# A change to a kernel

A Trainium2 kernel in raw Bass for eight cores. Each change is traced through the code before it is run; then its result is given, and at the end why.

## The inputs

From the reference program:

~~~python
D_MODEL = 1024
BATCH = 8
SEQ = 4096
DEPTH = 1
MLSTM_HEADS = 4
MLSTM_DIM = D_MODEL
MLSTM_HEAD_DIM = MLSTM_DIM // MLSTM_HEADS
MLSTM_CHUNK = 64
CONV_WIDTH = 3
SGU_DIM = D_MODEL
SGU_GROUPS = 8
SGU_GROUP_DIM = SGU_DIM // SGU_GROUPS
SGU_CHUNK = 128
FF_DIM = 4 * D_MODEL
N_BRANCH = 2
N_GATE_ROWS = 4
F_BIAS_LO = 3.0
F_BIAS_HI = 6.0
EPS = 1e-6
IN_SIZES = (2 * MLSTM_DIM, MLSTM_DIM, MLSTM_DIM, SGU_DIM, SGU_DIM, N_BRANCH * D_MODEL, N_GATE_ROWS * MLSTM_HEADS)
D_IN = 2 * MLSTM_DIM + MLSTM_DIM + MLSTM_DIM + SGU_DIM + SGU_DIM + N_BRANCH * D_MODEL + N_GATE_ROWS * MLSTM_HEADS
kernel_name = 'hybrid_mlstm_sgu_block'
def setup_inputs(seed: int = 0) -> dict:
    key = jax.random.key(seed)
    ks = jax.random.split(key, 20)
    D = D_MODEL
    H = MLSTM_HEADS
    nrm = jax.random.normal
    f32 = jnp.float32
    x = nrm(ks[0], (BATCH, SEQ, D), f32)
    c = nrm(ks[1], (BATCH, D), f32)
    w_ada = nrm(ks[2], (DEPTH, D, 6 * D), f32) * (0.5 * D ** -0.5)
    b_ada = 0.01 * nrm(ks[3], (DEPTH, 6 * D), f32)
    norm1_g = 1.0 + 0.01 * nrm(ks[4], (DEPTH, D), f32)
    norm2_g = 1.0 + 0.01 * nrm(ks[5], (DEPTH, D), f32)
    w_in = nrm(ks[6], (DEPTH, D, D_IN), f32) * D ** -0.5
    f_lin = jnp.linspace(F_BIAS_LO, F_BIAS_HI, H, dtype=f32)
    zeros_h = jnp.zeros((H,), f32)
    b_if = jnp.stack([zeros_h, f_lin, zeros_h, f_lin])[None] + 0.1 * nrm(ks[7], (DEPTH, N_GATE_ROWS, H), f32)
    conv_w = nrm(ks[8], (DEPTH, CONV_WIDTH, 2 * MLSTM_DIM), f32) * CONV_WIDTH ** -0.5
    conv_b = 0.01 * nrm(ks[9], (DEPTH, 2 * MLSTM_DIM), f32)
    mh_g = 1.0 + 0.01 * nrm(ks[10], (DEPTH, MLSTM_DIM), f32)
    ln_v_g = 1.0 + 0.01 * nrm(ks[11], (DEPTH, SGU_DIM), f32)
    ln_v_b = 0.01 * nrm(ks[12], (DEPTH, SGU_DIM), f32)
    w_s = nrm(ks[13], (DEPTH, SGU_GROUPS, SGU_CHUNK, SGU_CHUNK), f32) * SGU_CHUNK ** -0.5
    b_s = 1.0 + 0.1 * nrm(ks[14], (DEPTH, SGU_GROUPS, SGU_CHUNK), f32)
    w_out = nrm(ks[15], (DEPTH, D, D), f32) * D ** -0.5
    w1 = nrm(ks[16], (DEPTH, D, FF_DIM), f32) * D ** -0.5
    w2 = nrm(ks[17], (DEPTH, FF_DIM, D), f32) * FF_DIM ** -0.5
    normf_g = 1.0 + 0.01 * nrm(ks[18], (D,), f32)
    return {'x': x, 'c': c, 'w_ada': w_ada, 'b_ada': b_ada, 'norm1_g': norm1_g, 'norm2_g': norm2_g,
            'w_in': w_in, 'b_if': b_if, 'conv_w': conv_w, 'conv_b': conv_b, 'mh_g': mh_g,
            'ln_v_g': ln_v_g, 'ln_v_b': ln_v_b, 'w_s': w_s, 'b_s': b_s, 'w_out': w_out,
            'w1': w1, 'w2': w2, 'normf_g': normf_g}
~~~

## The kernel

This version passes the check below. Parts that the changes do not touch are left out, as marked.

~~~python
import numpy as np
import ml_dtypes
from contextlib import ExitStack
import concourse.bass as bass
import concourse.mybir as mybir
from concourse.bass_utils import run_bass_kernel_spmd
F32 = mybir.dt.float32
BF16 = mybir.dt.bfloat16
ALU = mybir.AluOpType
AF = mybir.ActivationFunctionType
D = 1024
S = 4096
NT = 32
DIN = 8208
EPS = 1e-6
ARENA_WORDS = 52992
ENGS = ["pe", "act", "dve", "pool", "sp"]
class Res:
    __slots__ = ("name", "lw", "rd")
    def __init__(self, name):
        self.name = name
        self.lw = None
        self.rd = []
class DSem:
    __slots__ = ("handle", "n", "last")
    def __init__(self, handle):
        self.handle = handle
        self.n = 0
        self.last = None
class Op:
    __slots__ = ("eng", "fn", "deps", "gid", "seg", "signal", "dsem", "dval", "count", "occ", "lat",
                 "pos", "fin", "nrem", "succ", "rdy", "waits", "is_bar", "line", "soft", "_excl", "rank")
SYNC_LAT = 0.35
class Sched:
    def __init__(self):
        self.all = []
        self.res = {}
        self.seg = 0
        self.by_rank = set()
        self.lead = 0
    def R(self, *key):
        r = self.res.get(key)
        if r is None:
            r = Res(key)
            self.res[key] = r
        return r
    def op(self, eng, fn, reads=(), writes=(), dsem=None, occ=0.3, lat=None):
        o = Op()
        o.eng = eng
        o.fn = fn
        o.gid = len(self.all)
        o.rank = o.gid - self.lead
        o.seg = self.seg
        o.signal = False
        o.dsem = dsem
        o.dval = 0
        o.count = 0
        o.occ = occ
        o.lat = occ if lat is None else lat
        o.is_bar = False
        import sys as _sys
        f_ = _sys._getframe(1)
        while f_.f_code.co_name != "build_program" and f_.f_back is not None and f_.f_code.co_name not in ("chunk_pair", "prep_part", "p2_proj", "ffn1"):
            f_ = f_.f_back
        o.line = f_.f_lineno
        deps = {}
        soft = set()
        hard = set()
        def add(d, is_soft=False):
            if d is not None and d.seg == o.seg:
                deps[d.gid] = d
                (soft if is_soft else hard).add(d.gid)
        excl = [r for r in reads if r.name[0] == "bank" and r not in writes]
        if excl:
            reads = [r for r in reads if r.name[0] != "bank"]
        for r in reads:
            add(r.lw)
        for w in writes:
            add(w.lw)
            for rr in w.rd:
                add(rr)
        for w in excl:
            lw = w.lw
            if lw is not None:
                add(lw, is_soft=(lw.eng == eng and w in getattr(lw, "_excl", ())))
            for rr in w.rd:
                add(rr)
        o._excl = excl
        writes = list(writes) + excl
        if dsem is not None:
            add(dsem.last, is_soft=True)
            dsem.n += 1
            o.dval = 16 * dsem.n
            dsem.last = o
        o.soft = soft - hard
        o.deps = list(deps.values())
        for r in reads:
            if r.rd and r.rd[-1].seg != o.seg:
                r.rd = []
            r.rd.append(o)
        for w in writes:
            w.lw = o
            w.rd = []
        self.all.append(o)
        return o
    def barrier(self):
        self.seg += 1
    def schedule(self):
        import heapq
        nseg = self.seg + 1
        segs = [[] for _ in range(nseg)]
        for o in self.all:
            segs[o.seg].append(o)
        order = {e: [] for e in ENGS}
        for si, ops in enumerate(segs):
            for o in ops:
                o.succ = []
                o.nrem = len(o.deps)
                o.rdy = 0.0
            for o in ops:
                for d in o.deps:
                    d.succ.append(o)
            urgent = si in self.by_rank
            ready = {e: [] for e in ENGS}
# ... lines 125 to 179 left out
        for e in ENGS:
            seen = {}
            for o in order[e]:
# ... lines 183 to 197 left out
                for key, (val, d) in need.items():
                    seen[key] = val
                    if d.dsem is None:
                        d.signal = True
                    o.waits.append(d)
        for e in ENGS:
            c = 0
# ... lines 205 to 209 left out
def build_program(debug=False, stop_after=99):
    nc = bass.Bass("TRN2", target_bir_lowering=False)
    SCH = Sched()
    R = SCH.R
    def din(name, shape, dt=F32):
        return nc.dram_tensor(name, list(shape), dt, kind="ExternalInput").ap()
    x = din("x", [S, D])
    c_b = din("c_b", [128, 8])
    w_ada = din("w_ada", [D, 6 * D])
    b_ada = din("b_ada", [1, 6 * D])
    n1gb = din("n1gb", [128, D])
    n2gp = din("n2gp", [128, 8])
    w_in = din("w_in", [D, DIN])
    bifb = din("bifb", [128, 512])
    cwp = din("cwp", [128, 48])
    cbp = din("cbp", [128, 16])
    mhgb = din("mhgb", [128, D])
    lngb = din("lngb", [128, D])
    lnbb = din("lnbb", [128, D])
    wsT = din("wsT", [128, 1024])
    bsp = din("bsp", [128, 8])
# ... lines 231 to 234 left out
    cmask = din("cmask", [128, 640])
    identb = din("identb", [128, 128], BF16)
    out = nc.dram_tensor("out", [S, D], F32, kind="ExternalOutput").ap()
    sk = "ExternalOutput" if debug else "Internal"
    mod_d = nc.dram_tensor("mod_d", [6 * D], F32, kind=sk).ap()
    mix_d = nc.dram_tensor("mix_d", [S, D], BF16, kind=sk).ap()
    hf_d = [nc.dram_tensor(f"hf{j}_d", [S, 256], F32, kind=sk).ap() for j in range(2)]
    wq_d = [nc.dram_tensor(f"wq{j}_d", [128, 8, 768], BF16, kind=sk).ap() for j in range(4)]
    wg_d = [nc.dram_tensor(f"wg{j}_d", [128, 8, 512], BF16, kind=sk).ap() for j in range(4)]
    mixa_d = nc.dram_tensor("mixa_d", [S, D], BF16, kind=sk).ap()
    x1_d = nc.dram_tensor("x1_d", [S, D], F32, kind=sk).ap()
    es = ExitStack()
    with es:
        arena = es.enter_context(nc.sbuf_tensor("arena", [128, ARENA_WORDS], F32))
        ps_all = es.enter_context(nc.psum_tensor("ps", [128, 4096], F32))[:, :]
        banks = [ps_all[:, i * 512:(i + 1) * 512] for i in range(8)]
        esem = {e: es.enter_context(nc.semaphore(f"sem_{e}")) for e in ENGS}
        nsem = [0]
        def new_dsem():
            nsem[0] += 1
            return DSem(es.enter_context(nc.semaphore(f"dsem{nsem[0]}")))
        ptr = [0]
        def alloc(shape, dt=F32):
            n = 1
            for s_ in shape[1:]:
                n *= s_
            nb = n * (4 if dt == F32 else 2)
            nb = (nb + 31) // 32 * 32
            off = ptr[0]
            ptr[0] += nb
            assert (ptr[0] <= top[0] or off >= top[0]) and ptr[0] <= ARENA_WORDS * 4, ("arena overflow", ptr[0], top[0])
            ap = arena[:, off // 4:(off + nb) // 4]
            if dt != F32:
                ap = ap.bitcast(dt)
            ap = ap[:, 0:n]
            if len(shape) == 3:
                ap = ap.rearrange("p (a b) -> p a b", a=shape[1], b=shape[2])
            return ap
        top = [ARENA_WORDS * 4]
        def alloc_top(shape, dt=F32):
            n = 1
            for s_ in shape[1:]:
                n *= s_
            nb = (n * (4 if dt == F32 else 2) + 31) // 32 * 32
            top[0] -= nb
            save = ptr[0]
            ptr[0] = top[0]
            ap = alloc(shape, dt)
            ptr[0] = save
            return ap
        def bank_bf(i):
            return banks[i][:, :].bitcast(BF16)
        def PB(i):
            return R("bank", i)
        def nfree(ap):
            n = 1
            for s_ in ap.shape[1:]:
                n *= s_
            return n
        def E(eng, fn, reads=(), writes=(), occ=0.3):
            return SCH.op(eng, fn, reads, writes, occ=occ)
        def DMA(q, o_ap, i_ap, reads, writes, sem, **kw):
            if q == "pool":
                sem = new_dsem()
            nbytes = nfree(o_ap) * o_ap.shape[0] * (4 if o_ap.dtype == F32 else 2)
            return SCH.op(q, lambda e, o_ap=o_ap, i_ap=i_ap, kw=kw: e.dma_start(out=o_ap, in_=i_ap, **kw),
                          reads, writes, dsem=sem, occ=0.4 if q == "sp" else 1.5, lat=3.0 + nbytes / (200e3 if q == 'sp' else 120e3))
        def MMG(items, reads, writes):
            def fn(e, items=items):
                ins = None
                for (o_, l_, r_, st, sp) in items:
                    ins = e.matmul(o_, l_, r_, start=st, stop=sp)
                return ins
            t = 0.0
            for (o_, l_, r_, st, sp) in items:
                t += max(64, nfree(r_)) * 0.000417 * (4 if l_.dtype == F32 else 1) + 0.0025
            return SCH.op("pe", fn, reads, writes, occ=t, lat=t + 0.15)
        def TRG(items, reads, writes):
            def fn(e, items=items):
                ins = None
                for (o_, i_) in items:
                    ins = e.transpose(o_, i_, ident)
                return ins
            t = 0.065 * len(items)
            return SCH.op("pe", fn, reads, writes, occ=t, lat=t + 0.15)
        def ACTF(o_, i_, func, reads, writes, eng="act", **kw):
            t = 0.17 + nfree(o_) * 0.000833 + (0.19 if "accum_out" in kw else 0.0)
            t += 0.093 * sum(not isinstance(kw.get(n_, 1.0), float) for n_ in ("scale", "bias"))
            return SCH.op("act", lambda e, o_=o_, i_=i_, func=func, kw=kw: e.activation(o_, i_, func, **kw),
                          reads, writes, occ=t)
        def vcost(eng, o_):
            if eng == "dve":
                return 0.16 if nfree(o_) < 16 else 0.18 + nfree(o_) * 0.00104
            return 0.15 + nfree(o_) * 0.0022
        def TS(eng, o_, i_, s1, s2, op0, op1, reads, writes):
            t = vcost(eng, o_) if eng == "dve" else 0.2 + nfree(o_) * 0.0012
            if op1 is None:
                return E(eng, lambda e, o_=o_, i_=i_: e.tensor_scalar(o_, i_, s1, None, op0), reads, writes, t)
            return E(eng, lambda e, o_=o_, i_=i_: e.tensor_scalar(o_, i_, s1, s2, op0, op1), reads, writes, t)
        def TT(eng, o_, a_, b_, op, reads, writes):
            return E(eng, lambda e, o_=o_, a_=a_, b_=b_, op=op: e.tensor_tensor(o_, a_, b_, op), reads, writes,
                     0.6 if op == ALU.pow else vcost(eng, o_))
        def STT(o_, a_, sc, b_, op0, op1, reads, writes):
            return E("dve", lambda e, o_=o_, a_=a_, sc=sc, b_=b_, op0=op0, op1=op1:
                     e.scalar_tensor_tensor(o_, a_, sc, b_, op0, op1), reads, writes, vcost("dve", o_))
        def RSTD(ve_ap, out_ap, r_in, r_out):
            return TT("pool", out_ap, ve_ap, neghalf[:, 0:1], ALU.pow, [r_in, RC], [r_out])
        csem = new_dsem()
        RC = R("consts")
        ident = alloc([128, 128], BF16)
        cm = alloc([128, 640])
        maskF = cm[:, 0:128]
        maskB = cm[:, 128:256]
        ones = cm[:, 256:384]
        maskFq = cm[:, 384:512]
        maskBq = cm[:, 512:640]
        neghalf = alloc([128, 8])
        cB = alloc([128, 8])
        bifs = alloc([128, 512])
        cws = alloc([128, 48])
        cbs = alloc([128, 16])
        bss = alloc([128, 8])
        n2gs = alloc([128, 8])
        for (dst, src) in [(ident, identb), (cm, cmask), (cB, c_b), (bifs, bifb), (cws, cwp), (cbs, cbp),
                           (bss, bsp), (n2gs, n2gp)]:
            DMA("sp", dst, src, [], [RC], csem)
        E("pool", lambda e: e.memset(neghalf, -0.5), [], [RC])
        hT = alloc([128, 8, S], BF16)
        base_persist = ptr[0]
        def RH(i):
            return R("hT", i)
        cact = alloc([128, 8])
        csig = alloc([128, 8])
        bada_s = alloc([1, 6 * D])
        NW0 = 4
        rowb = [alloc([1, 512]) for _ in range(NW0)]
        wst = [alloc([128, 8, 512]) for _ in range(NW0)]
        wst_sem = [new_dsem() for _ in range(NW0)]
        row_sem = [new_dsem() for _ in range(NW0)]
        DMA("sp", bada_s[0:1, :], b_ada[0:1, :], [], [RC], csem)
        ACTF(cact, cB, AF.Silu, [RC], [R("cact")])
        RMOD = R("mod_d")
        for nb in range(12):
            b = nb % NW0
            DMA("sp", wst[b], w_ada[:, nb * 512:(nb + 1) * 512].rearrange("(kc p) n -> p kc n", p=128),
                [], [R("wst", b)], wst_sem[b])
            MMG([(banks[b][0:1, 0:512], cact[:, kc:kc + 1], wst[b][:, kc, :], kc == 0, kc == 7) for kc in range(8)],
                [R("cact"), R("wst", b)], [PB(b)])
            TT("dve", rowb[b][0:1, :], banks[b][0:1, 0:512], bada_s[0:1, nb * 512:(nb + 1) * 512], ALU.add,
               [PB(b), RC], [R("rowb", b)])
            DMA("sp", mod_d[nb * 512:(nb + 1) * 512].rearrange("(o n) -> o n", o=1), rowb[b][0:1, :],
                [R("rowb", b)], [RMOD], row_sem[b])
        SCH.barrier()
        ptr[0] = base_persist
        wsgu = alloc([128, 8, 3072], BF16)
        wsgu_sem = new_dsem()
        RW = R("lnc")
        RWs = [R("wsgu", 0), R("wsgu", 1)]
        wss = alloc([128, 8, 128], BF16)
        def p2_weight_loads(after):
            DMA("pool", wsgu[:, :, 0:2048], w_in[:, 4096:6144].rearrange("(kc p) n -> p kc n", p=128), after, [RWs[0]], None)
            DMA("pool", wsgu[:, :, 2048:3072], w_in[:, 7168:8192].rearrange("(kc p) n -> p kc n", p=128), after, [RWs[1]], None)
            DMA("pool", wss, wsT.rearrange("p (g q) -> p g q", g=8), after, [R("wss")], None)
        lgs = alloc([128, D])
        lbs = alloc([128, D])
        DMA("sp", lgs, lngb, [], [RW], wsgu_sem)
        DMA("sp", lbs, lnbb, [], [RW], wsgu_sem)
        base_p2w = ptr[0]
        A1b = alloc([128, D])
        B1b = alloc([128, D])
        tln = alloc([128, D])
        n1s = tln
        p1sem = new_dsem()
        DMA("sp", n1s, n1gb, [], [R("p1c")], p1sem)
        DMA("sp", A1b, mod_d[1024:2048].partition_broadcast(128), [RMOD], [R("p1c")], p1sem)
        DMA("sp", B1b, mod_d[0:1024].partition_broadcast(128), [RMOD], [R("p1c")], p1sem)
        STT(A1b, A1b, 1.0, n1s, ALU.add, ALU.mult, [R("p1c")], [R("A1b")])
        NXB = 2
        xb = [alloc([128, D]) for _ in range(NXB)]
        xsem = [new_dsem() for _ in range(NXB)]
        junk = alloc([128, D], BF16)
        ss = alloc([128, 64])
        t1 = [alloc([128, D])]
        xh = [alloc([128, D], BF16)] * 2
        def phase1_tile(i):
            k3, k2 = i % NXB, i % 2
            DMA("sp", xb[k3], x[i * 128:(i + 1) * 128, :], [], [R("xb", k3)], xsem[k3])
            ACTF(junk, xb[k3], AF.Square, [R("xb", k3)], [R("junk"), R("ss", i)], accum_out=ss[:, i:i + 1])
            TS("dve", ss[:, 32 + i:33 + i], ss[:, i:i + 1], 1.0 / D, EPS, ALU.mult, ALU.add, [R("ss", i)], [R("ve", i)])
            RSTD(ss[:, 32 + i:33 + i], ss[:, i:i + 1], R("ve", i), R("rs", i))
            STT(t1[0], xb[k3], ss[:, i:i + 1], A1b, ALU.mult, ALU.mult, [R("xb", k3), R("rs", i), R("A1b")], [R("t1", 0)])
            TT("dve", xh[k2], t1[0], B1b, ALU.add, [R("t1", 0), R("p1c")], [R("xh", 0)])
            TRG([(bank_bf(7)[:, kc * 128:(kc + 1) * 128], xh[k2][:, kc * 128:(kc + 1) * 128]) for kc in range(8)],
                [R("xh", 0), RC], [PB(7)])
            ACTF(hT[:, :, i * 128:(i + 1) * 128], bank_bf(7).rearrange("p (a b) -> p a b", a=8, b=128), AF.Copy,
                 [PB(7)], [RH(i)])
        wg = alloc_top([128, 8, 16], BF16)
        DMA("pool", wg, w_in[:, 8192:8208].rearrange("(kc p) n -> p kc n", p=128), [], [R("wg")], None)
        precast = []
        for h in range(4):
            for j, c0 in enumerate((0, 1024, 2048)):
                precast.append((wq_d[h][:, :, j * 256:(j + 1) * 256], c0 + h * 256, R("wq_d", h, j)))
        for h in range(4):
            for j, c0 in enumerate((3072, 6144)):
                precast.append((wg_d[h][:, :, j * 256:(j + 1) * 256], c0 + h * 256, R("wg_d", h, j)))
        def cast_weights(i):
            if 8 <= i < 8 + len(precast):
                dst, c0, rr = precast[i - 8]
                DMA("pool", dst, w_in[:, c0:c0 + 256].rearrange("(kc p) n -> p kc n", p=128), [R("ss", i)], [rr], None)
        sg = [alloc([128, D])]
        gu = [alloc([128, D]) for _ in range(2)]
        gv = [alloc([128, D]) for _ in range(2)]
        vn = [alloc([128, D], BF16)] * 2
        yb = alloc([128, D])
        mxb = [alloc([128, D], BF16)] * 2
        mxb_sem = [new_dsem()] * 2
        st2 = alloc([128, 32 * 16])
        def RM(i):
            return R("mix_d", i)
        def p2_proj(i):
            for g in range(6):
                MMG([(banks[g][:, 0:512], hT[:, kc, i * 128:(i + 1) * 128], wsgu[:, kc, g * 512:(g + 1) * 512],
                      kc == 0, kc == 7) for kc in range(8)], [RH(i)] + RWs, [PB(g)])
        phase1_tile(0)
        phase1_tile(1)
        p2_weight_loads([R("ss", 1)])
        p2_proj(0)
        for i in range(NT):
            k = i % 2
            sb = i * 16
            if i + 2 < NT:
                phase1_tile(i + 2)
                cast_weights(i + 2)
            def act_u():
                for hh in range(2):
                    cs = slice(hh * 512, (hh + 1) * 512)
                    ACTF(gu[k][:, cs], banks[hh][:, :], AF.Gelu, [PB(hh)], [R("gu", k, hh)])
            def act_v():
                for hh in range(2):
                    cs = slice(hh * 512, (hh + 1) * 512)
                    ACTF(gv[k][:, cs], banks[2 + hh][:, :], AF.Gelu, [PB(2 + hh)], [R("gv", k, hh)])
                    E("dve", lambda e, o_=st2[:, sb + hh * 6:sb + hh * 6 + 6], i_=gv[k][:, cs]: e.bn_stats(o_, i_),
                      [R("gv", k, hh)], [R("st2", i, hh)])
            def act_m():
                for hh in range(2):
                    cs = slice(hh * 512, (hh + 1) * 512)
                    ACTF(sg[0][:, cs], banks[4 + hh][:, :], AF.Sigmoid, [PB(4 + hh)], [R("sg", 0, hh)])
            if i % 2 == 0:
                act_u(); act_v(); act_m()
            else:
                act_m(); act_v(); act_u()
            if i + 1 < NT:
                p2_proj(i + 1)
            E("dve", lambda e, o_=st2[:, sb + 12:sb + 14], i_=st2[:, sb:sb + 12]: e.bn_aggr(o_, i_),
              [R("st2", i, 0), R("st2", i, 1)], [R("mv", i)])
            TS("dve", st2[:, sb + 14:sb + 15], st2[:, sb + 13:sb + 14], EPS, None, ALU.add, None,
               [R("mv", i)], [R("ve2", i)])
            RSTD(st2[:, sb + 14:sb + 15], st2[:, sb + 15:sb + 16], R("ve2", i), R("rs2", i))
            STT(tln, gv[k], st2[:, sb + 12:sb + 13], lgs, ALU.subtract, ALU.mult,
                [R("gv", k, 0), R("gv", k, 1), R("mv", i), RW], [R("tln")])
            STT(vn[k], tln, st2[:, sb + 15:sb + 16], lbs, ALU.mult, ALU.add, [R("tln"), R("rs2", i), RW], [R("vn", 0)])
            for rnd in range(2):
                bk = 6
                MMG([(banks[bk][:, (g8 % 4) * 128:(g8 % 4 + 1) * 128], wss[:, g8, :], vn[k][:, g8 * 128:(g8 + 1) * 128],
                      True, True) for g8 in range(4 * rnd, 4 * rnd + 4)], [R("vn", 0), R("wss")], [PB(bk)])
                for g8 in range(4 * rnd, 4 * rnd + 4):
                    gs = slice(g8 * 128, (g8 + 1) * 128)
                    STT(yb[:, gs], banks[bk][:, (g8 % 4) * 128:(g8 % 4 + 1) * 128], bss[:, g8:g8 + 1], gu[k][:, gs],
                        ALU.add, ALU.mult, [PB(bk), RC, R("gu", k, g8 // 4)], [R("yb", g8)])
            TT("pool", mxb[k], yb, sg[0], ALU.mult,
               [R("yb", g8) for g8 in range(8)] + [R("sg", 0, 0), R("sg", 0, 1)], [R("mxb", 0)])
            DMA("sp", mix_d[i * 128:(i + 1) * 128, :], mxb[k], [R("mxb", 0)], [RM(i)], mxb_sem[k])
        SCH.barrier()
        ptr[0] = base_persist
        if stop_after <= 2:
            return finish(nc, SCH, esem, None)
        gsc = {nm: alloc([128, 128]) for nm in ["uF", "sF", "uB", "sB"]}
        wvi = alloc([128, 256])
        base_heads = ptr[0]
        G = alloc([128, 32, 16])
        SPf = alloc([128, 128])
        SPb = alloc([128, 128])
        tmpe = alloc([128, 128])
        RG = R("gates")
        for i in range(NT):
            MMG([(banks[0][:, i * 16:(i + 1) * 16], hT[:, kc, i * 128:(i + 1) * 128], wg[:, kc, :], kc == 0, kc == 7)
                 for kc in range(8)], [RH(i), R("wg")], [PB(0)])
        TT("dve", G.rearrange("p a b -> p (a b)"), banks[0][:, :], bifs, ALU.add, [PB(0), RC], [RG])
        for (SPx, c0, key) in [(SPf, 4, "SPf"), (SPb, 12, "SPb")]:
            ACTF(tmpe.rearrange("p (a b) -> p a b", a=32, b=4), G[:, :, c0:c0 + 4], AF.Exp, [RG], [R("tmpe")], scale=-1.0)
            ACTF(SPx, tmpe, AF.Ln, [R("tmpe")], [R(key)], bias=1.0)
        MMG([(banks[1][:, 0:128], maskF, SPf, True, True)], [R("SPf"), RC], [PB(1)])
        MMG([(banks[1][:, 128:256], maskB, SPb, True, True)], [R("SPb"), RC], [PB(1)])
        MMG([(banks[1][:, 256:384], ones, SPf, True, True)], [R("SPf"), RC], [PB(1)])
        MMG([(banks[1][:, 384:512], ones, SPb, True, True)], [R("SPb"), RC], [PB(1)])
        RGS = R("gsc")
        ACTF(gsc["sF"], banks[1][:, 256:384], AF.Exp, [PB(1)], [RGS], scale=-1.0)
        ACTF(gsc["sB"], banks[1][:, 384:512], AF.Exp, [PB(1)], [RGS], scale=-1.0)
        TT("dve", tmpe.rearrange("p (a b) -> p a b", a=32, b=4), banks[1][:, 0:128].rearrange("p (a b) -> p a b", a=32, b=4),
           G[:, :, 0:4], ALU.add, [PB(1), RG, R("SPf"), R("SPb")], [R("tmpe")])
        ACTF(gsc["uF"], tmpe, AF.Exp, [R("tmpe")], [RGS])
        TT("dve", tmpe.rearrange("p (a b) -> p a b", a=32, b=4), banks[1][:, 128:256].rearrange("p (a b) -> p a b", a=32, b=4),
           G[:, :, 8:12], ALU.add, [PB(1), RG, RGS], [R("tmpe")])
        ACTF(gsc["uB"], tmpe, AF.Exp, [R("tmpe")], [RGS])
        for ci, nm in enumerate(["F", "B"]):
# ... lines 540 to 546 left out
        ptr[0] = base_heads
        NS = 10
# ... lines 549 to 573 left out
        NSM = 8
        sml = alloc([128, NSM * 8])
        E("pool", lambda e: e.memset(halo, 0.0), [], [R("halo", c_) for c_ in range(4)])
        def RHF(hh_, i):
            return R("hf_d", hh_ % 2, i)
        def load_qkv(h):
            DMA("sp", wqkv, wq_d[h], [R("wq_d", h, j) for j in range(3)], [R("wqkv")], wqkv_sem)
        def load_og(h):
            DMA("sp", wog, wg_d[h], [R("wg_d", h, j) for j in range(2)], [R("wog")], wog_sem)
            DMA("sp", mhs[h % 2], mhgb[:, h * 256:(h + 1) * 256], [], [R("mhs", h % 2)], mhs_sem[h % 2])
        free_slots = list(range(NS))
        slot_of = {}
        BQ = [0, 1]
        BV, BOG, BN, BD = 2, 3, {"F": 4, "B": 5}, 6
        qctr = [0]
        def conv_w(h, ct):
            return (0 if ct < 2 else 8) + h * 2 + (ct % 2)
# ... lines 591 to 602 left out
        def prep_qk(h, b, ct):
# ... lines 604 to 609 left out
            RA = R("acc", a)
# ... lines 611 to 619 left out
            else:
                ACTF(kTb[b % 2][:, ct - 2, :], ac, AF.Silu, [RA, RC], [R("kT", b % 2, ct - 2)], bias=cbs[:, cti:cti + 1])
        def prep_v(h, b, pr):
            sl = slot_of[(h, b)]
            for j in range(2):
# ... lines 625 to 636 left out
        def prep_s(h, b):
# ... lines 638 to 652 left out
            ACTF(ktS[sl].rearrange("p a b -> p (a b)"), bank_bf(BV), AF.Copy, [PB(BV)], [R("kt", sl)])
        def prep_part(h, b, m):
            if m == 0:
                if b == 0:
# ... lines 657 to 708 left out
        def chunk_pair(hF, iF, hB, iB):
# ... lines 710 to 713 left out
            RSM = R("sml", t % NSM)
            if hF is not None:
                recur("F", hF, iF)
            if hB is not None:
                bsl = slice(iB * 128, (iB + 1) * 128)
                k3 = t % 3
                DMA("sp", hfi[k3], hf_d[hB % 2][bsl, :], [RHF(hB, iB)], [R("hfi", k3)], hfi_sem[k3])
# ... lines 721 to 723 left out
                RT = R("tg", k2)
# ... lines 725 to 749 left out
                DMA("sp", hf_d[hF % 2][fsl, :], hfo[k2], [R("hfo", k2)], [RHF(hF, iF)], hfo_sem[k2])
# ... lines 751 to 759 left out
                DMA("sp", mixa_d[bsl, hB * 256:(hB + 1) * 256], mxo[k2], [R("mxo", k2)], [R("mixa_d", iB, hB)], mxo_sem[k2])
# ... lines 761 to 777 left out
        ptr[0] = 0
        if stop_after <= 3:
            return finish(nc, SCH, esem, None)
        ptr[0] = base_persist - 8 * S * 2
        top[0] = ARENA_WORDS * 4
# ... lines 783 to 787 left out
        RWO = R("wo")
        RWF = R("wf")
# ... lines 790 to 803 left out
        DMA("sp", g1s, mod_d[2048:3072].partition_broadcast(128), [RMOD], [RWO], wosem)
        DMA("sp", g2s, mod_d[5120:6144].partition_broadcast(128), [RMOD], [RWF], wfsem)
        DMA("sp", nfs, nfgb, [], [RWF], wfsem)
        DMA("sp", A2p, mod_d[4096:5120].rearrange("(c p) -> p c", p=128), [RMOD], [RWF], wfsem,
            allow_slow_non_contiguous=True)
        DMA("sp", B2p, mod_d[3072:4096].rearrange("(c p) -> p c", p=128), [RMOD], [RWF], wfsem,
            allow_slow_non_contiguous=True)
# ... lines 811 to 822 left out
        def RX1(i):
            return R("x1_d", i)
# ... lines 825 to 828 left out
            DMA("sp", mxi[k3], mix_d[ts_, :], [RM(i)], [R("mxi", k3)], mxi_sem[k3])
            DMA("sp", xi[k3], x[ts_, :], [], [R("xi", k3)], xi_sem[k3])
            DMA("sp", mai[k3], mixa_d[ts_, :], [R("mixa_d", i, hh_) for hh_ in range(4)], [R("mai", k3)], mai_sem[k3])
# ... lines 832 to 842 left out
            DMA("sp", x1_d[ts_, :], x1o[k], [R("x1o", k)], [RX1(i)], x1o_sem[k])
        SCH.barrier()
        ptr[0] = base_p4
# ... lines 846 to 858 left out
        NG = S // 256
        for g in range(NG):
# ... lines 861 to 865 left out
                DMA("sp", xg[kg][:, s_, :], x1_d[ts_, :], [RX1(i)], [R("xg", kg, s_)], xg_sem[kg][s_])
# ... lines 867 to 877 left out
            rh2 = [R("h2T", kg, 0), R("h2T", kg, 1)]
            def ffn1(ft):
                bk = ft % 3
                MMG([(banks[bk][:, 0:256], w1s[:, kc, ft * 128:(ft + 1) * 128], h2T[kg][:, kc, :], kc == 0, kc == 7)
                     for kc in range(8)], rh2 + RW1, [PB(bk)])
# ... lines 883 to 911 left out
                out_ops.append(DMA("sp", out[ts_, :], tf[s_], [R("tf", s_, 0), R("tf", s_, 1)], [R("out", i)], ob_sem[s_]))
        return finish(nc, SCH, esem, out_ops)
def finish(nc, SCH, esem, out_ops):
    order = SCH.schedule()
    def replay(e, h):
        for o in order[e]:
            for d in o.waits:
                if d.dsem is not None:
                    h.wait_ge(d.dsem.handle, d.dval)
                else:
                    h.wait_ge(esem[d.eng], d.count)
            if o.fn is None:
                if o.signal:
                    h.nop().then_inc(esem[e], 1)
                continue
            ins = o.fn(h)
            if o.dsem is not None:
                ins.then_inc(o.dsem.handle, 16)
            elif o.signal:
                ins.then_inc(esem[e], 1)
    with nc.Block() as block:
        @block.tensor
        def _(h):
            replay("pe", h)
        @block.scalar
        def _(h):
            replay("act", h)
        @block.vector
        def _(h):
            replay("dve", h)
        @block.gpsimd
        def _(h):
            replay("pool", h)
        @block.sync
        def _(h):
            replay("sp", h)
    return nc
def host_inputs(b, x, c, w_ada, b_ada, norm1_g, norm2_g, w_in, b_if, conv_w, conv_b, mh_g,
                ln_v_g, ln_v_b, w_s, b_s, w_out, w1, w2, normf_g):
    f = np.float32
    def bc(v):
        return np.ascontiguousarray(np.broadcast_to(np.asarray(v, f).reshape(1, -1), (128, v.size)))
# ... lines 954 to 956 left out
    cm = np.concatenate([mF, mB, np.ones((128, 128), f), mF / 16.0, mB / 16.0], axis=1)
    cw = np.asarray(conv_w[0], f)
    cwp = np.ascontiguousarray(cw.reshape(3, 16, 128).transpose(2, 1, 0).reshape(128, 48))
    cbp = np.ascontiguousarray(np.asarray(conv_b[0], f).reshape(16, 128).T)
# ... lines 961 to 983 left out
def kernel(**inputs):
    inputs = {k: np.asarray(v) for k, v in inputs.items()}
    nc = build_program()
    in_maps = [host_inputs(b, **inputs) for b in range(8)]
    res = run_bass_kernel_spmd(nc, in_maps, core_ids=list(range(8)))
    return np.stack([np.asarray(r["out"], dtype=np.float32) for r in res.results], axis=0)
~~~

## The check

Each version is built for the chip and then run in the instruction-level simulator with its race detector on. The run must end, and the outputs must be finite and agree with the reference within bounds. A version can fail by a data race, a semaphore race, a deadlock, NaN or inf, wrong values, a read of memory that it has not written, or a refusal by the build. The simulator fills memory that was never written with NaN and refuses most reads of bytes that still belong to an earlier tile. The race detector takes semaphore waits and drains, with what follows from them, as order. Queue order serves between TensorE's matmuls and transposes, except in the row-tile case below; on another engine it does not order a compute instruction's write after an earlier compute instruction's read, whatever the distance. It also counts as data races, when nothing orders them, two engines on one PSUM bank and 32-partition quadrant, reads included; two matmuls from different row tiles of one tiling mode into one bank and quadrant; and two Pool instructions in which different Q7 cores both read or both write the same 16 partitions, the cores being counted from each operand's start partition. A wait on an engine's compute instruction covers its earlier compute instructions. Most reads of SBUF or PSUM bytes last written under another tensor's name are refused, padding included.

## Change 1, to the kernel above

~~~diff
--- before.py
+++ after.py
@@ -60,7 +60,7 @@
         o.is_bar = False
         import sys as _sys
         f_ = _sys._getframe(1)
-        while f_.f_code.co_name != "build_program" and f_.f_back is not None and f_.f_code.co_name not in ("chunk_pair", "prep_part", "p2_proj", "ffn1"):
+        while f_.f_code.co_name != "build_program" and f_.f_back is not None and f_.f_code.co_name not in ("chunk_pair", "prep_part", "p2_proj", "p2_gates", "norm1_a", "norm1_b", "norm1_t", "mod_part", "mod_load", "ffn1"):
             f_ = f_.f_back
         o.line = f_.f_lineno
         deps = {}
@@ -103,6 +103,16 @@
             w.rd = []
         self.all.append(o)
         return o
+    def alias(self, old, new):
+        prev = []
+        for key in old:
+            r = self.R(*key)
+            prev += ([r.lw] if r.lw is not None else []) + r.rd
+        prev = list({o.gid: o for o in prev}.values())
+        for key in new:
+            r = self.R(*key)
+            assert r.lw is None and not r.rd, key
+            r.rd = list(prev)
     def barrier(self):
         self.seg += 1
     def schedule(self):
@@ -299,7 +309,7 @@
             nbytes = nfree(o_ap) * o_ap.shape[0] * (4 if o_ap.dtype == F32 else 2)
             return SCH.op(q, lambda e, o_ap=o_ap, i_ap=i_ap, kw=kw: e.dma_start(out=o_ap, in_=i_ap, **kw),
                           reads, writes, dsem=sem, occ=0.4 if q == "sp" else 1.5, lat=3.0 + nbytes / (200e3 if q == 'sp' else 120e3))
-        def MMG(items, reads, writes):
+        def MMG(items, reads, writes, share=1):
             def fn(e, items=items):
                 ins = None
                 for (o_, l_, r_, st, sp) in items:
@@ -308,6 +318,7 @@
             t = 0.0
             for (o_, l_, r_, st, sp) in items:
                 t += max(64, nfree(r_)) * 0.000417 * (4 if l_.dtype == F32 else 1) + 0.0025
+            t /= share
             return SCH.op("pe", fn, reads, writes, occ=t, lat=t + 0.15)
         def TRG(items, reads, writes):
             def fn(e, items=items):
@@ -339,7 +350,6 @@
                      e.scalar_tensor_tensor(o_, a_, sc, b_, op0, op1), reads, writes, vcost("dve", o_))
         def RSTD(ve_ap, out_ap, r_in, r_out):
             return TT("pool", out_ap, ve_ap, neghalf[:, 0:1], ALU.pow, [r_in, RC], [r_out])
-        csem = new_dsem()
         RC = R("consts")
         ident = alloc([128, 128], BF16)
         cm = alloc([128, 640])
@@ -357,79 +367,117 @@
         n2gs = alloc([128, 8])
         for (dst, src) in [(ident, identb), (cm, cmask), (cB, c_b), (bifs, bifb), (cws, cwp), (cbs, cbp),
                            (bss, bsp), (n2gs, n2gp)]:
-            DMA("sp", dst, src, [], [RC], csem)
+            DMA("sp", dst, src, [], [RC], new_dsem())
         E("pool", lambda e: e.memset(neghalf, -0.5), [], [RC])
         hT = alloc([128, 8, S], BF16)
         base_persist = ptr[0]
         def RH(i):
             return R("hT", i)
-        cact = alloc([128, 8])
-        csig = alloc([128, 8])
-        bada_s = alloc([1, 6 * D])
-        NW0 = 4
-        rowb = [alloc([1, 512]) for _ in range(NW0)]
-        wst = [alloc([128, 8, 512]) for _ in range(NW0)]
-        wst_sem = [new_dsem() for _ in range(NW0)]
-        row_sem = [new_dsem() for _ in range(NW0)]
-        DMA("sp", bada_s[0:1, :], b_ada[0:1, :], [], [RC], csem)
-        ACTF(cact, cB, AF.Silu, [RC], [R("cact")])
+        SCH.by_rank.add(SCH.seg)
         RMOD = R("mod_d")
-        for nb in range(12):
-            b = nb % NW0
-            DMA("sp", wst[b], w_ada[:, nb * 512:(nb + 1) * 512].rearrange("(kc p) n -> p kc n", p=128),
-                [], [R("wst", b)], wst_sem[b])
-            MMG([(banks[b][0:1, 0:512], cact[:, kc:kc + 1], wst[b][:, kc, :], kc == 0, kc == 7) for kc in range(8)],
-                [R("cact"), R("wst", b)], [PB(b)])
-            TT("dve", rowb[b][0:1, :], banks[b][0:1, 0:512], bada_s[0:1, nb * 512:(nb + 1) * 512], ALU.add,
-               [PB(b), RC], [R("rowb", b)])
-            DMA("sp", mod_d[nb * 512:(nb + 1) * 512].rearrange("(o n) -> o n", o=1), rowb[b][0:1, :],
-                [R("rowb", b)], [RMOD], row_sem[b])
-        SCH.barrier()
-        ptr[0] = base_persist
-        wsgu = alloc([128, 8, 3072], BF16)
-        wsgu_sem = new_dsem()
-        RW = R("lnc")
-        RWs = [R("wsgu", 0), R("wsgu", 1)]
+        G = alloc_top([128, 32, 16])
+        wsgu = [alloc([128, 8, 512], BF16) for _ in range(6)]
         wss = alloc([128, 8, 128], BF16)
-        def p2_weight_loads(after):
-            DMA("pool", wsgu[:, :, 0:2048], w_in[:, 4096:6144].rearrange("(kc p) n -> p kc n", p=128), after, [RWs[0]], None)
-            DMA("pool", wsgu[:, :, 2048:3072], w_in[:, 7168:8192].rearrange("(kc p) n -> p kc n", p=128), after, [RWs[1]], None)
-            DMA("pool", wss, wsT.rearrange("p (g q) -> p g q", g=8), after, [R("wss")], None)
         lgs = alloc([128, D])
         lbs = alloc([128, D])
-        DMA("sp", lgs, lngb, [], [RW], wsgu_sem)
-        DMA("sp", lbs, lnbb, [], [RW], wsgu_sem)
-        base_p2w = ptr[0]
         A1b = alloc([128, D])
         B1b = alloc([128, D])
-        tln = alloc([128, D])
-        n1s = tln
-        p1sem = new_dsem()
-        DMA("sp", n1s, n1gb, [], [R("p1c")], p1sem)
-        DMA("sp", A1b, mod_d[1024:2048].partition_broadcast(128), [RMOD], [R("p1c")], p1sem)
-        DMA("sp", B1b, mod_d[0:1024].partition_broadcast(128), [RMOD], [R("p1c")], p1sem)
-        STT(A1b, A1b, 1.0, n1s, ALU.add, ALU.mult, [R("p1c")], [R("A1b")])
-        NXB = 2
+        NXB = 3
         xb = [alloc([128, D]) for _ in range(NXB)]
         xsem = [new_dsem() for _ in range(NXB)]
-        junk = alloc([128, D], BF16)
+        xh = [alloc([128, D], BF16) for _ in range(2)]
         ss = alloc([128, 64])
-        t1 = [alloc([128, D])]
-        xh = [alloc([128, D], BF16)] * 2
-        def phase1_tile(i):
-            k3, k2 = i % NXB, i % 2
-            DMA("sp", xb[k3], x[i * 128:(i + 1) * 128, :], [], [R("xb", k3)], xsem[k3])
-            ACTF(junk, xb[k3], AF.Square, [R("xb", k3)], [R("junk"), R("ss", i)], accum_out=ss[:, i:i + 1])
+        st2 = alloc([128, 4 * 16])
+        wg = alloc([128, 8, 16], BF16)
+        cact = alloc([128, 8])
+        bada = alloc([128, 512])
+        row = alloc([128, 512])
+        wst = alloc([128, 8, 512])
+        base_mod = ptr[0]
+        bsem = new_dsem()
+        msem = new_dsem()
+        wasem = [new_dsem() for _ in range(8)]
+        wst2 = wst.rearrange("p a b -> p (a b)")
+        wad = [wsgu[4 + j].bitcast(F32).rearrange("p a b -> p (a b)") for j in range(2)]
+        wad += [wst2[:, 0:2048], wst2[:, 2048:4096]] + [alloc([128, 2048]) for _ in range(4)]
+        n1s = lgs
+        for j in range(4):
+            DMA("sp", bada[32 * j:32 * j + 1, :], b_ada[0:1, j * 512:(j + 1) * 512], [], [R("bada")], new_dsem())
+        ACTF(cact, cB, AF.Silu, [RC], [R("cact")])
+        def load_x(i):
+            DMA("sp", xb[i % NXB], x[i * 128:(i + 1) * 128, :], [], [R("xb", i % NXB)], xsem[i % NXB])
+        for kc in range(8):
+            DMA("sp", wad[kc], w_ada[kc * 128:(kc + 1) * 128, 0:2048], [], [R("wad", kc)], wasem[kc])
+            if kc == 1:
+                load_x(0)
+                DMA("sp", n1s, n1gb, [], [R("lgs")], msem)
+        load_x(1)
+        def p2_weight_loads():
+            for n, g in enumerate((2, 3, 0, 1, 4, 5)):
+                c0 = 4096 + g * 512 if g < 4 else 7168 + (g - 4) * 512
+                DMA("pool", wsgu[g], w_in[:, c0:c0 + 512].rearrange("(kc p) n -> p kc n", p=128),
+                    [R("wad", 4)] if n == 0 else [], [R("wsgu", g)], None)
+                if n == 2:
+                    DMA("pool", wss, wsT.rearrange("p (g q) -> p g q", g=8), [], [R("wss")], None)
+                    DMA("pool", wg, w_in[:, 8192:8208].rearrange("(kc p) n -> p kc n", p=128), [], [R("wg")], None)
+        for kc in range(8):
+            MMG([(banks[0][32 * j:32 * j + 1, 0:512], cact[:, kc:kc + 1], wad[kc][:, j * 512:(j + 1) * 512], kc == 0, kc == 7)
+                 for j in range(4)], [R("cact"), R("wad", kc)], [PB(0)], share=3)
+            if kc == 4:
+                for j in range(2):
+                    SCH.alias([("wad", j)], [("wsgu", 4 + j)])
+                p2_weight_loads()
+        lnsem = new_dsem()
+        for j in range(4):
+            pr = slice(32 * j, 32 * j + 1)
+            TT("dve", row[pr, :], banks[0][pr, :], bada[pr, :], ALU.add, [PB(0), R("bada")], [R("row", j)])
+            MMG([(banks[1 + j][:, 0:512], ones[pr, 0:128], row[pr, :], True, True)], [R("row", j), RC], [PB(1 + j)])
+        for j in range(2):
+            cs = slice(j * 512, (j + 1) * 512)
+            ACTF(B1b[:, cs], banks[1 + j][:, :], AF.Copy, [PB(1 + j)], [R("B1b")])
+            STT(A1b[:, cs], banks[3 + j][:, :], 1.0, n1s[:, cs], ALU.add, ALU.mult, [PB(3 + j), R("lgs")], [R("A1b")])
+        DMA("sp", lgs, lngb, [R("B1b"), R("A1b")], [R("lgs")], lnsem)
+        DMA("sp", lbs, lnbb, [], [R("lbs")], new_dsem())
+        def norm1_a(i):
+            k3 = i % NXB
+            ACTF(xh[i % 2], xb[k3], AF.Square, [R("xb", k3)], [R("xh", i % 2), R("ss", i)], accum_out=ss[:, i:i + 1])
             TS("dve", ss[:, 32 + i:33 + i], ss[:, i:i + 1], 1.0 / D, EPS, ALU.mult, ALU.add, [R("ss", i)], [R("ve", i)])
             RSTD(ss[:, 32 + i:33 + i], ss[:, i:i + 1], R("ve", i), R("rs", i))
-            STT(t1[0], xb[k3], ss[:, i:i + 1], A1b, ALU.mult, ALU.mult, [R("xb", k3), R("rs", i), R("A1b")], [R("t1", 0)])
-            TT("dve", xh[k2], t1[0], B1b, ALU.add, [R("t1", 0), R("p1c")], [R("xh", 0)])
+        def norm1_b(i):
+            k3, k2 = i % NXB, i % 2
+            e = "dve" if i == 0 else "pool"
+            ACTF(xb[k3], xb[k3], AF.Copy, [R("xb", k3), R("rs", i)], [R("xb", k3)], scale=ss[:, i:i + 1])
+            TT(e, xb[k3], xb[k3], A1b, ALU.mult, [R("xb", k3), R("A1b")], [R("xb", k3)])
+            TT(e, xh[k2], xb[k3], B1b, ALU.add, [R("xb", k3), R("B1b")], [R("xh", k2)])
+        def norm1_t(i):
+            k2 = i % 2
             TRG([(bank_bf(7)[:, kc * 128:(kc + 1) * 128], xh[k2][:, kc * 128:(kc + 1) * 128]) for kc in range(8)],
-                [R("xh", 0), RC], [PB(7)])
+                [R("xh", k2), RC], [PB(7)])
             ACTF(hT[:, :, i * 128:(i + 1) * 128], bank_bf(7).rearrange("p (a b) -> p a b", a=8, b=128), AF.Copy,
                  [PB(7)], [RH(i)])
-        wg = alloc_top([128, 8, 16], BF16)
-        DMA("pool", wg, w_in[:, 8192:8208].rearrange("(kc p) n -> p kc n", p=128), [], [R("wg")], None)
+        norm1_a(0)
+        load_x(2)
+        norm1_a(1)
+        norm1_b(0)
+        norm1_t(0)
+        norm1_b(1)
+        norm1_t(1)
+        norm1_a(2)
+        load_x(3)
+        SCH.alias([("wad", kc) for kc in range(2, 8)],
+                  [("sg", k, hh) for k in range(2) for hh in range(2)] + [("gu", k, hh) for k in range(2) for hh in range(2)]
+                  + [("gv", k, hh) for k in range(2) for hh in range(2)] + [("vn", k) for k in range(2)]
+                  + [("mxb",), ("wst",)])
+        ptr[0] = base_mod
+        gu = [alloc([128, D]) for _ in range(2)]
+        gv = [alloc([128, D]) for _ in range(2)]
+        sg = [alloc([128, D]) for _ in range(2)]
+        vn = [alloc([128, D], BF16) for _ in range(2)]
+        mxb = [alloc([128, D], BF16)] * 2
+        mxb_sem = [new_dsem()] * 2
+        bh = alloc([128, 8])
+        TS("dve", wss, wss, 0.5, None, ALU.mult, None, [R("wss")], [R("wss")])
+        TS("dve", bh, bss, 0.5, None, ALU.mult, None, [RC], [R("bh")])
         precast = []
         for h in range(4):
             for j, c0 in enumerate((0, 1024, 2048)):
@@ -441,85 +489,97 @@
             if 8 <= i < 8 + len(precast):
                 dst, c0, rr = precast[i - 8]
                 DMA("pool", dst, w_in[:, c0:c0 + 256].rearrange("(kc p) n -> p kc n", p=128), [R("ss", i)], [rr], None)
-        sg = [alloc([128, D])]
-        gu = [alloc([128, D]) for _ in range(2)]
-        gv = [alloc([128, D]) for _ in range(2)]
-        vn = [alloc([128, D], BF16)] * 2
-        yb = alloc([128, D])
-        mxb = [alloc([128, D], BF16)] * 2
-        mxb_sem = [new_dsem()] * 2
-        st2 = alloc([128, 32 * 16])
+        wst_sem = new_dsem()
+        b2sem = new_dsem()
+        rowsem = new_dsem()
+        def mod_load(n):
+            c0 = 2048 + n * 512
+            DMA("sp", wst, w_ada[:, c0:c0 + 512].rearrange("(kc p) n -> p kc n", p=128), [R("ss", 3 + 3 * n)], [R("wst")], wst_sem)
+            for j in range(4):
+                DMA("sp", bada[32 * j:32 * j + 1, 0:128], b_ada[0:1, c0 + j * 128:c0 + (j + 1) * 128], [], [R("bada")], b2sem)
+        def mod_part(n):
+            c0 = 2048 + n * 512
+            MMG([(banks[6][32 * j:32 * j + 1, 0:128], cact[:, kc:kc + 1], wst[:, kc, j * 128:(j + 1) * 128], kc == 0, kc == 7)
+                 for kc in range(8) for j in range(4)], [R("cact"), R("wst")], [PB(6)], share=3)
+            for j in range(4):
+                pr = slice(32 * j, 32 * j + 1)
+                TT("dve", row[pr, 0:128], banks[6][pr, 0:128], bada[pr, 0:128], ALU.add,
+                   [PB(6), R("bada")], [R("row", j)])
+                DMA("sp", mod_d[c0 + j * 128:c0 + (j + 1) * 128].rearrange("(o n) -> o n", o=1), row[pr, 0:128],
+                    [R("row", j)], [RMOD], rowsem)
         def RM(i):
             return R("mix_d", i)
+        RG = R("gates")
         def p2_proj(i):
-            for g in range(6):
-                MMG([(banks[g][:, 0:512], hT[:, kc, i * 128:(i + 1) * 128], wsgu[:, kc, g * 512:(g + 1) * 512],
-                      kc == 0, kc == 7) for kc in range(8)], [RH(i)] + RWs, [PB(g)])
-        phase1_tile(0)
-        phase1_tile(1)
-        p2_weight_loads([R("ss", 1)])
+            for g in (2, 3, 0, 1, 4, 5):
+                MMG([(banks[g][:, 0:512], hT[:, kc, i * 128:(i + 1) * 128], wsgu[g][:, kc, :],
+                      kc == 0, kc == 7) for kc in range(8)], [RH(i), R("wsgu", g)], [PB(g)])
+        def p2_gates(i):
+            MMG([(banks[6][:, 0:16], hT[:, kc, i * 128:(i + 1) * 128], wg[:, kc, :], kc == 0, kc == 7)
+                 for kc in range(8)], [RH(i), R("wg")], [PB(6)])
+            TT("dve", G[:, i, :], banks[6][:, 0:16], bifs[:, i * 16:(i + 1) * 16], ALU.add, [PB(6), RC], [RG])
         p2_proj(0)
         for i in range(NT):
             k = i % 2
-            sb = i * 16
+            sb = (i % 4) * 16
             if i + 2 < NT:
-                phase1_tile(i + 2)
-                cast_weights(i + 2)
-            def act_u():
-                for hh in range(2):
-                    cs = slice(hh * 512, (hh + 1) * 512)
-                    ACTF(gu[k][:, cs], banks[hh][:, :], AF.Gelu, [PB(hh)], [R("gu", k, hh)])
-            def act_v():
-                for hh in range(2):
-                    cs = slice(hh * 512, (hh + 1) * 512)
-                    ACTF(gv[k][:, cs], banks[2 + hh][:, :], AF.Gelu, [PB(2 + hh)], [R("gv", k, hh)])
-                    E("dve", lambda e, o_=st2[:, sb + hh * 6:sb + hh * 6 + 6], i_=gv[k][:, cs]: e.bn_stats(o_, i_),
-                      [R("gv", k, hh)], [R("st2", i, hh)])
-            def act_m():
-                for hh in range(2):
-                    cs = slice(hh * 512, (hh + 1) * 512)
-                    ACTF(sg[0][:, cs], banks[4 + hh][:, :], AF.Sigmoid, [PB(4 + hh)], [R("sg", 0, hh)])
-            if i % 2 == 0:
-                act_u(); act_v(); act_m()
-            else:
-                act_m(); act_v(); act_u()
+                norm1_b(i + 2)
+            if i + 3 < NT:
+                norm1_a(i + 3)
+                cast_weights(i + 3)
+            if i + 4 < NT:
+                load_x(i + 4)
+            for hh in range(2):
+                cs = slice(hh * 512, (hh + 1) * 512)
+                ACTF(gv[k][:, cs], banks[2 + hh][:, :], AF.Gelu, [PB(2 + hh)], [R("gv", k, hh)])
+                E("dve", lambda e, o_=st2[:, sb + hh * 6:sb + hh * 6 + 6], i_=gv[k][:, cs]: e.bn_stats(o_, i_),
+                  [R("gv", k, hh)], [R("st2", i % 4, hh)], 0.7)
+            for hh in range(2):
+                cs = slice(hh * 512, (hh + 1) * 512)
+                ACTF(gu[k][:, cs], banks[hh][:, :], AF.Gelu, [PB(hh)], [R("gu", k, hh)])
+            for hh in range(2):
+                cs = slice(hh * 512, (hh + 1) * 512)
+                ACTF(sg[k][:, cs], banks[4 + hh][:, :], AF.Tanh, [PB(4 + hh)], [R("sg", k, hh)], scale=0.5)
+            p2_gates(i)
             if i + 1 < NT:
                 p2_proj(i + 1)
+            if i % 3 == 1 and i < 24:
+                mod_load(i // 3)
+            if i % 3 == 0 and 3 <= i < 27:
+                mod_part(i // 3 - 1)
             E("dve", lambda e, o_=st2[:, sb + 12:sb + 14], i_=st2[:, sb:sb + 12]: e.bn_aggr(o_, i_),
-              [R("st2", i, 0), R("st2", i, 1)], [R("mv", i)])
+              [R("st2", i % 4, 0), R("st2", i % 4, 1)], [R("mv", i % 4)])
             TS("dve", st2[:, sb + 14:sb + 15], st2[:, sb + 13:sb + 14], EPS, None, ALU.add, None,
-               [R("mv", i)], [R("ve2", i)])
-            RSTD(st2[:, sb + 14:sb + 15], st2[:, sb + 15:sb + 16], R("ve2", i), R("rs2", i))
-            STT(tln, gv[k], st2[:, sb + 12:sb + 13], lgs, ALU.subtract, ALU.mult,
-                [R("gv", k, 0), R("gv", k, 1), R("mv", i), RW], [R("tln")])
-            STT(vn[k], tln, st2[:, sb + 15:sb + 16], lbs, ALU.mult, ALU.add, [R("tln"), R("rs2", i), RW], [R("vn", 0)])
+               [R("mv", i % 4)], [R("ve2", i % 4)])
+            RSTD(st2[:, sb + 14:sb + 15], st2[:, sb + 15:sb + 16], R("ve2", i % 4), R("rs2", i % 4))
+            rgv = [R("gv", k, 0), R("gv", k, 1)]
+            STT(gv[k], gv[k], st2[:, sb + 12:sb + 13], lgs, ALU.subtract, ALU.mult, rgv + [R("mv", i % 4), R("lgs")], rgv)
+            STT(vn[k], gv[k], st2[:, sb + 15:sb + 16], lbs, ALU.mult, ALU.add, rgv + [R("rs2", i % 4), R("lbs")], [R("vn", k)])
+            if i + 2 < NT:
+                norm1_t(i + 2)
             for rnd in range(2):
-                bk = 6
-                MMG([(banks[bk][:, (g8 % 4) * 128:(g8 % 4 + 1) * 128], wss[:, g8, :], vn[k][:, g8 * 128:(g8 + 1) * 128],
-                      True, True) for g8 in range(4 * rnd, 4 * rnd + 4)], [R("vn", 0), R("wss")], [PB(bk)])
+                MMG([(banks[6][:, (g8 % 4) * 128:(g8 % 4 + 1) * 128], wss[:, g8, :], vn[k][:, g8 * 128:(g8 + 1) * 128],
+                      True, True) for g8 in range(4 * rnd, 4 * rnd + 4)], [R("vn", k), R("wss")], [PB(6)])
                 for g8 in range(4 * rnd, 4 * rnd + 4):
                     gs = slice(g8 * 128, (g8 + 1) * 128)
-                    STT(yb[:, gs], banks[bk][:, (g8 % 4) * 128:(g8 % 4 + 1) * 128], bss[:, g8:g8 + 1], gu[k][:, gs],
-                        ALU.add, ALU.mult, [PB(bk), RC, R("gu", k, g8 // 4)], [R("yb", g8)])
-            TT("pool", mxb[k], yb, sg[0], ALU.mult,
-               [R("yb", g8) for g8 in range(8)] + [R("sg", 0, 0), R("sg", 0, 1)], [R("mxb", 0)])
-            DMA("sp", mix_d[i * 128:(i + 1) * 128, :], mxb[k], [R("mxb", 0)], [RM(i)], mxb_sem[k])
+                    STT(gu[k][:, gs], banks[6][:, (g8 % 4) * 128:(g8 % 4 + 1) * 128], bh[:, g8:g8 + 1], gu[k][:, gs],
+                        ALU.add, ALU.mult, [PB(6), R("bh"), R("gu", k, g8 // 4)], [R("gu", k, g8 // 4)])
+            ryb = [R("gu", k, 0), R("gu", k, 1)]
+            rsg = [R("sg", k, 0), R("sg", k, 1)]
+            STT(mxb[k], sg[k], 1.0, gu[k], ALU.add, ALU.mult, ryb + rsg, [R("mxb")])
+            DMA("sp", mix_d[i * 128:(i + 1) * 128, :], mxb[k], [R("mxb")], [RM(i)], mxb_sem[k])
         SCH.barrier()
         ptr[0] = base_persist
+        top[0] = ARENA_WORDS * 4
         if stop_after <= 2:
             return finish(nc, SCH, esem, None)
         gsc = {nm: alloc([128, 128]) for nm in ["uF", "sF", "uB", "sB"]}
         wvi = alloc([128, 256])
         base_heads = ptr[0]
-        G = alloc([128, 32, 16])
         SPf = alloc([128, 128])
         SPb = alloc([128, 128])
         tmpe = alloc([128, 128])
-        RG = R("gates")
-        for i in range(NT):
-            MMG([(banks[0][:, i * 16:(i + 1) * 16], hT[:, kc, i * 128:(i + 1) * 128], wg[:, kc, :], kc == 0, kc == 7)
-                 for kc in range(8)], [RH(i), R("wg")], [PB(0)])
-        TT("dve", G.rearrange("p a b -> p (a b)"), banks[0][:, :], bifs, ALU.add, [PB(0), RC], [RG])
+        SCH.by_rank.add(SCH.seg)
         for (SPx, c0, key) in [(SPf, 4, "SPf"), (SPb, 12, "SPb")]:
             ACTF(tmpe.rearrange("p (a b) -> p a b", a=32, b=4), G[:, :, c0:c0 + 4], AF.Exp, [RG], [R("tmpe")], scale=-1.0)
             ACTF(SPx, tmpe, AF.Ln, [R("tmpe")], [R(key)], bias=1.0)
~~~

### Trace

1. Hunks in order.
 - The frame-name list grows; it is only bookkeeping for `o.line`.
 - `alias(old, new)` copies the last writer and readers of the old resources into `rd` of fresh ones.
 - `MMG` gains `share`, a cost only.
 - `csem` goes; each constant gets its own semaphore.
 - The modulation phase and its barrier go. `w_ada[:, 0:2048]` now streams into `wad[0..7]`: 0 and 1 in `wsgu[4..5]`, 2 and 3 in `wst`, 4 to 7 above `base_mod`. PSUM banks 0 to 4 serve it.
 - `phase1_tile` splits into `norm1_a`, `norm1_b` and `norm1_t`.
 - `ptr[0] = base_mod` reuses the space of `wad[4..7]` for `gu`, `gv`, `sg`, `vn`, `mxb` and `bh`.
 - Remaining modulation columns go through `mod_load` and `mod_part` in bank 6.
 - Sigmoid becomes tanh with halved `wss` and `bh`.
 - Gates move into the loop; `G` sits at the top of the arena.

2. Space. Constants: 256+2560+32+32+2048+192+64+32+32 = 5248; with `hT` 65536, `base_persist` = 70784. `wsgu` 49152 gives 119936; `wss` 2048, 121984; `lgs, lbs, A1b, B1b` 16384, 138368; `xb` 12288, 150656; `xh` 4096, 154752; `ss`, `st2` and `wg`, 256 each, 155520; `cact` 32, `bada` and `row` 4096, 159648; `wst` 16384, `base_mod` = 176032. Four more `wad` of 8192 end at 208800. The limit is 52992*4 - 2048 (`G`) = 209920. It fits with 1120 bytes left.

3. Column-tiled matmuls. `banks[0][32 * j:32 * j + 1, 0:512]` with `kc == 0` as start: four groups are open in one bank, for j = 0..3, each in its own quadrant. Does one start clear another group? The Trainium skill's PSUM page gives the zero region as bank by quadrants written, so the groups are independent. M=1 occupies one quadrant. These are column tiles with the same row tile, which may share a bank. Closed.

4. Broadcast matmuls: `ones[pr, 0:128], row[pr, :]` have K=1 at partition 32j, so different row tiles, but each writes `banks[1 + j]`. No two row tiles share a bank. `row` is written by the `TT` before, under `R("row", j)`. Banks 1 and 2 are mod 0:1024 into `B1b`; banks 3 and 4 are 1024:2048 into `A1b`, matching the old shift and scale. Closed.

5. `wsgu[4..5]` against `wad[0..1]`. At kc == 4 the alias runs after the matmuls of kc 0 and 1 have been recorded: `rd` of `("wsgu", 4)` holds the DMA and the matmul of `wad[0]`. The weight DMA has `[R("wsgu", g)]` in writes, so it depends on both. The keys are fresh at that point, so the assert holds. Closed.

6. `wst` and the buffers over `wad[4..7]`. `alias([("wad", kc) for kc in range(2, 8)], ...)` names `sg`, `gu`, `gv`, `vn`, `mxb` and `wst`. Now the layout from `base_mod`, relative bytes: `gu` 0..8192, `gv` 8192..16384, `sg` 16384..24576, `vn` 24576..28672, `mxb` 28672..30720, `bh` 30720..30752. `wad[7]` is relative 24576..32768. So `bh` lies on `wad[7]` columns 1536 to 1543. Is `("bh",)` in the alias list? It is not.

7. What orders the write of `bh`? `TS("dve", bh, bss, 0.5, None, ALU.mult, None, [RC], [R("bh")])` depends on the last writer of `RC` alone, the `memset` of `neghalf`. `R("bh")` is fresh with empty `rd`. The DMA into `wad[7]` is on `sp` with `wasem[7]` and writes `R("wad", 7)`; the matmul of kc 7 reads it on `pe`. No dependency leads from either to this `TS`.

8. Could DVE's queue order close it? The `row` `TT`s wait on the matmul of kc 7 through `PB(0)`. If `bh` stood behind them on DVE, that earlier wait would order it. The emitted order comes from `schedule`, whose body is partly left out; the segment is added to `by_rank`. The printed parts show `heapq`, `nrem`, `rdy` and per-engine `ready` lists, hence a list scheduler over ready operations, with rank as likely preference among them.

9. Times by the cost model. The eight constant DMAs chain through writes of `RC`, about 3 us each or more, so `RC` is ready near 25 to 27 us. `cact` also needs `RC`, so the kc matmuls begin after it. Each group costs 4*0.8565/3 = 1.14 us, eight about 9 us, so bank 0 is complete near 37 us. Between, DVE has nothing else ready except `bh` (and `wss` when its load lands). A scheduler that takes a ready operation on an idle engine puts the `bh` write before the `row` `TT`s, and it then runs while kc 0 to 7 are being multiplied.

10. Consequence. The DVE write to `wad[7]` columns 1536..1543 is unordered with PE's read of those bytes for j == 3. If the DMA has landed earlier, one slice of the `A1b` source is damaged. The detector reports the race before values are compared.

11. Remaining places. `mod_load` runs at i = 1, 4, ..., 22 for n = 0..7; `mod_part` at i = 3, ..., 24 for n = 0..7. Columns 2048..6143 are covered, and the printed later reads of `mod_d` start at 2048. Nobody reads the unwritten first part.

12. `st2` now has four slots; resources `st2`, `mv`, `ve2` and `rs2` are keyed by `i % 4`, so reuse at i+4 waits on readers. `xh` as Square's junk output is in `R("xh", k2)`, and `norm1_b` overwrites it through the same key. Closed.

13. Tanh: (tanh(m/2)+1) * 0.5*(ws v + bs) * u equals the sigmoid product; `wss` and `bh` each carry the half once. `lgs` is reloaded after the writes of `B1b` and `A1b`, and as a write it waits for both `STT` reads of `n1s`. Closed.

14. `G` at the top with `top[0]` reset: whether head buffers reach it before the gate work ends depends on left-out allocations and barriers, so it is left open.

15. Weighing. The one unprotected new access found is `bh` over `wad[7]`, missing from the alias list. It is harmless only if the unseen scheduler keeps the `bh` write behind a `row` `TT` on DVE; the ready-list structure speaks against that. The forecast is a data race between DVE's `bh` write and the kc 7 matmul.

Verdict before the run: it fails with a data race (chance of passing: 14 in 100).

### Result

The version failed with a data race.

~~~text
RaceCondition: Single-core race (core 0)
READ(arena) without proper synchronization with prior op WRITE(arena) which is DVE instruction #4, but this READ is only synchronized with DVE instructions through #0.
Prior Instruction I-22096 : DVE TensorScalarPtr out=[dt.float32@arena_set+51688:[[52992, 128], [1, 8]]] in=[dt.float32@arena_set+1296:[[52992, 128], [1, 8]], 0.5] op0=AluOpType.mult reverse0=False op1=AluOpType.bypass reverse1=False apply_transpose=False is_tensor_scalar_addr=False is_scalar_tensor_tensor=False is_tensor_tensor_scan=False negate_second_output=False 
Current Instruction I-86 :  PE Matmult out=[dt.float32@ps_set+393216:[[4096, 1], [1, 512]]] in=[dt.float32@arena_set+51688:[[52992, 128], [1, 512]], dt.float32@arena_set+38887:[[52992, 128], [1, 1]]] start_tensor_calc=False stop_tensor_calc=True tile_size=(128, 32) tile_position=(0, 96)  update:S[sem_pe]++1
~~~

## Trying a fix

Steps 6, 7 and 10 found it: I-22096 writes `bh` at word 51688 (byte 206752 = 176032 + 30720), and I-86 is the kc 7, j = 3 matmul reading `wad[7]` from column 1536. The repair must give `("bh",)` the old users as predecessors.

~~~diff
--- before.py
+++ after.py
@@ -468,5 +468,5 @@
                   [("sg", k, hh) for k in range(2) for hh in range(2)] + [("gu", k, hh) for k in range(2) for hh in range(2)]
                   + [("gv", k, hh) for k in range(2) for hh in range(2)] + [("vn", k) for k in range(2)]
-                  + [("mxb",), ("wst",)])
+                  + [("mxb",), ("bh",), ("wst",)])
         ptr[0] = base_mod
         gu = [alloc([128, D]) for _ in range(2)]
~~~

`R("bh")` is fresh at the alias call, so the assert holds. Its write then waits for every `wad` DMA and matmul from kc 2 to 7; none of them needs `bh`, so no cycle arises. The other buffers over `wad` are already named, and space and semaphore counts stay as they were. The remaining risk is a later fault that this early race hid, in the loop or where the left-out head buffers meet `G`. Chance of passing: 83 in 100.

The patched version passed the check.

The run confirms the cause and the cure in the simulator; the patched version was not run on a chip. The named key adds order behind the kc 7 matmul, which already follows the others through `PB(0)`, and behind the Pool load of `wsgu[2]`, which reads `R("wad", 4)`. It gives up writing `bh` beside the modulation. "The repair must give `("bh",)` the old users as predecessors" is too strong: `bh` on bytes that no `wad` uses would do as well.

## Why change 1 failed

The deciding rule is in the Trainium skill's architecture page: engines run in parallel and only semaphores order them. Before the change, `bss` was read directly from its place among the constants, and a barrier parted the modulation's buffers from the later ones.

A chip could be harmed. If the `wad[7]` load lands before the `bh` write and the matmul reads after that write, the matmul multiplies `bh` values.

The trace in hindsight. Steps 6 and 7 decided it: the overlap and the missing dependency.

Step 9 is loose in two places. "near 25 to 27 us" is too low: the eight latencies sum to 24 + 3.3 = 27.3, and the `memset` of `neghalf` follows them. By the same model `bh` and `cact` become ready together, so on an idle DVE the `bh` write runs beside the Silu, before the kc 0 matmul rather than during kc 0 to 7.

Steps 8 and 9 rested on the left-out body of `schedule`; the result settles that `bh` was placed early. The message names the matmul only. The patched version keeps `G` at the top and passes, so step 14's doubt did not fail in the simulator.

To carry over. When a change reuses a region inside one segment and carries dependencies over by a hand-written alias list, compute the byte range of every buffer allocated after the pointer reset, and check that each one overlapping an old buffer is named in that list or is ordered after the old buffer's users by another dependency.
